# A change to a kernel

A Trainium2 kernel in Tile. Each change is traced through the code before it is run; then its result is given, and at the end why.

## The inputs

From the reference program:

~~~python
D_MODEL = 1024
BATCH = 1
SEQ = 2048
DEPTH = 1
HEAD_DIM = 64
GLA_WIDTH = 3 * D_MODEL // 8
HGRN_WIDTH = 3 * D_MODEL // 8
MLSTM_WIDTH = D_MODEL - GLA_WIDTH - HGRN_WIDTH
GLA_HEADS = GLA_WIDTH // HEAD_DIM
GLA_DK = HEAD_DIM // 2
GLA_GATE_RANK = 16
GLA_GATE_TAU = 16.0
HGRN_HEADS = HGRN_WIDTH // HEAD_DIM
HGRN_DK = HEAD_DIM
MLSTM_HEADS = MLSTM_WIDTH // HEAD_DIM
MLSTM_CONV = 4
D_FF = 4 * D_MODEL
CHUNK = 64
EPS = 1e-6
IN_SPLITS = (GLA_HEADS * GLA_DK, GLA_HEADS * GLA_DK, GLA_WIDTH, GLA_GATE_RANK, GLA_WIDTH,
             HGRN_HEADS * HGRN_DK, HGRN_HEADS * HGRN_DK, HGRN_WIDTH, HGRN_WIDTH,
             2 * MLSTM_WIDTH, MLSTM_WIDTH, MLSTM_HEADS, MLSTM_HEADS, MLSTM_WIDTH)
D_IN = sum(IN_SPLITS)
IN_OFFSETS = tuple(int(o) for o in np.cumsum(IN_SPLITS)[:-1])
kernel_name = 'hybrid_gla_hgrn2_mlstm_adaln_trunk'
_first_inputs = setup_inputs
_narrow_inputs = setup_inputs
~~~

The reference program's inputs, by name, type and shape:

~~~text
x: float32 [1, 2048, 1024]
c: float32 [1, 1024]
w_ada: float32 [1, 1024, 6144]
b_ada: float32 [1, 6144]
norm_mix: float32 [1, 1024]
norm_mlp: float32 [1, 1024]
w_in: float32 [1, 1024, 3736]
gla_w_gate: float32 [1, 16, 192]
gla_b_gate: float32 [1, 192]
gla_norm: float32 [1, 64]
hgrn_lb_logits: float32 [1, 384]
hgrn_norm: float32 [1, 64]
mlstm_conv: float32 [1, 4, 512]
mlstm_gate_b: float32 [1, 8]
mlstm_norm: float32 [1, 256]
w_out: float32 [1, 1024, 1024]
w_ff1: float32 [1, 1024, 4096]
w_ff2: float32 [1, 4096, 1024]
final_norm: float32 [1024]
~~~

## The kernel

This version passes the check below. Parts that the changes do not touch are left out, as marked.

~~~python
import numpy as np
from contextlib import ExitStack
import concourse.bass as bass
from concourse import mybir
F32 = mybir.dt.float32
F32R = mybir.dt.float32r
AF = mybir.ActivationFunctionType
ALU = mybir.AluOpType
AX = mybir.AxisListType
PSUM = bass.MemoryType.PSUM
DRAM = bass.MemoryType.DRAM
P = 128
S = 2048
D = 1024
KT = D // P
TQ = 512
NQ = S // TQ
EPS = 1e-6
NEG = -1e30
GW, HW_, MW = 384, 384, 256
OFF = {}
_o = 0
# ... lines 23 to 27 left out
D_IN = _o
GROUPS = [("f", (("hf", 0, 384),)),
# ... lines 30 to 37 left out
GN = [sum(e - b for _, b, e in g) for _, g in GROUPS]
class _K:
    pass
def _chain(gens):
    for g in gens:
        yield from g
def _layout(inp):
# ... lines 45 to 58 left out
    gains = np.concatenate([np.tile(f("gla_norm")[0], 6), np.tile(f("hgrn_norm")[0], 6),
# ... lines 60 to 78 left out
PC_C, PC_B, PC_NM, PC_NF, PC_FN, PC_G, PC_CV = 0, 8, 56, 64, 72, 80, 88
def trunk(ctx, tc, I, out, stage=9):
    nc = tc.nc
    V, A, G, T = nc.vector, nc.scalar, nc.gpsimd, nc.tensor
# ... lines 83 to 85 left out
    pool = lambda name, bufs=1, **k: ctx.enter_context(tc.tile_pool(name=name, bufs=bufs, **k))
# ... lines 87 to 90 left out
    mpx, ipx = ExitStack(), ExitStack()
    mpool = lambda name, bufs: mpx.enter_context(tc.tile_pool(name=name, bufs=bufs, side="right"))
    m1 = mpool("m1", 1)
    wp = pool("wp")
    ipool = ipx.enter_context(tc.tile_pool(name="ip", bufs=1))
    cst = cp.tile([P, 652], F32, name="cst")
# ... lines 97 to 101 left out
    pc = cp.tile([P, 104], F32, name="pc")
    dma(out=pc, in_=I["pc"])
    gateb = cp.tile([4, 2], F32, name="gateb")
    dma(out=gateb, in_=I["gateb"])
    wgate = cp.tile([17, 192], F32, name="wgate")
    dma(out=wgate, in_=I["wgate"])
    mod = cp.tile([P, 48], F32, name="mod")
    A1 = cp.tile([P, 16], F32, name="A1")
    cond = cp.tile([P, 8], F32, name="cond")
    epsb = cp.tile([P, 1], F32, name="epsb")
    V.memset(epsb, EPS)
    R = _K()
    R.zq = [dp.tile([TQ, 3, 576], F32, name=f"zq{q}") for q in range(NQ)]
    R.zv = [dp.tile([TQ, 1024], F32, name=f"zv{q}") for q in range(NQ)]
    R.zg = [dp.tile([TQ, 1024], F32, name=f"zg{q}") for q in range(NQ)]
    R.zm = [dp.tile([4, P, TQ], F32, name=f"zm{q}") for q in range(NQ)]
    gm = [cp.tile([P, 2, 128], F32, name=f"gm{i}") for i in range(NQ)]
# ... lines 119 to 121 left out
    def ahead():
        return tc.high_priority(offset=lead[0])
    def mm(ps, l, r, start, stop):
        T.matmul(out=ps, lhsT=l, rhs=r, start=start, stop=stop)
    def late():
        return tc.high_priority(offset=-LATE)
    def mm_late(ps, l, r, start, stop):
        with late():
            T.matmul(out=ps, lhsT=l, rhs=r, start=start, stop=stop)
    def tr_late(**k):
        with late():
            T.transpose(**k)
    def ln_exp(after):
        with tc.issue_after(after.ins):
            p_ = A.preload_act_table_set("natural_log_exp_and_others")
        return tc.issue_after(p_.ins)
    def split(hi, lo, src):
        A.copy(out=hi, in_=src)
        V.tensor_tensor(out=lo, in0=src, in1=hi.bitcast(F32), op=ALU.subtract)
    def weights(src, n, lp=None):
        with ahead():
            raw = wp.tile([P, 1024], F32, tag="raw", name="raw", bufs=2)
            r = raw[:, 0:n]
            dma(out=r, in_=src)
            wt = (lp or wp).tile([P, 2, 1024], F32R, tag="wt", name="wt", bufs=4 if lp else 3)
            split(wt[:, 0, 0:n], wt[:, 1, 0:n], r)
        return wt[:, :, 0:n]
    def ring():
        return wp.tile([P, 2, TQ], F32R, tag="ht", name="ht", bufs=10)
    def m5(shape=(P, TQ)):
        return wp.tile(list(shape), F32, tag="m5", name="m5", bufs=4)
    def stat(tag, bufs):
        return wp.tile([P, TQ], F32, tag=tag, name=tag, bufs=bufs)
    def modulate(hi, lo, src, rs, a_, b_):
        V.scalar_tensor_tensor(out=src, in0=src, scalar=a_, in1=rs, op0=ALU.mult, op1=ALU.mult)
        A.activation(out=hi, in_=src, func=AF.Identity, bias=b_)
        V.scalar_tensor_tensor(out=lo, in0=src, scalar=b_, in1=hi.bitcast(F32), op0=ALU.add, op1=ALU.subtract)
    def sq_acc(sm, src, first):
        if first:
            return A.activation(out=sm, in_=src, func=AF.Square)
        sq = m5()[:, 0:src.shape[-1]]
        last = A.activation(out=sq, in_=src, func=AF.Square)
        V.scalar_tensor_tensor(out=sm, in0=sm, scalar=EPS / 7 * KT, in1=sq, op0=ALU.add, op1=ALU.add)
        return last
    def newton(x, y, t, scale):
        V.tensor_scalar(out=x, in0=x, scalar1=scale, scalar2=EPS, op0=ALU.mult, op1=ALU.add)
        V.tensor_tensor(out=t, in0=y, in1=y, op=ALU.mult)
        V.scalar_tensor_tensor(out=t, in0=t, scalar=-0.5, in1=x, op0=ALU.mult, op1=ALU.mult)
        V.scalar_tensor_tensor(out=y, in0=t, scalar=1.5, in1=y, op0=ALU.add, op1=ALU.mult)
    def rstd(dst, sm, last):
        n = sm.shape[-1]
        ps = psd.tile([P, 512], F32, tag="psd", name="ps_ms")[:, 0:n]
        mm(ps, ones, sm, True, True)
        with ln_exp(last):
            A.activation(out=dst, in_=ps, func=AF.Ln, scale=1.0 / D)
            A.activation(out=dst, in_=dst, func=AF.Exp, scale=-0.5)
        V.tensor_tensor(out=sm, in0=dst, in1=dst, op=ALU.mult)
        V.scalar_tensor_tensor(out=sm, in0=ps, scalar=-0.5 / D, in1=sm, op0=ALU.mult, op1=ALU.mult)
        V.scalar_tensor_tensor(out=dst, in0=sm, scalar=1.5, in1=dst, op0=ALU.add, op1=ALU.mult)
    ada_tags, acc_tags = [], ["prod", "sdt", "alb"]
    def ada(m, o, n, slow=False):
        h, o_ = divmod(o, 512)
        kn, nt = 512 // n, n // P
        if slow:
            acc = stat("sm", 2)[:, 0:n]
        else:
            acc_tags.append(acc_tags.pop(0))
            acc = m1.tile([P, 512], F32, tag=acc_tags[-1], name="ada_acc")[:, 0:n]
        for k in range(0, KT, kn):
            if slow:
                w = m5((P, kn, n))
            else:
                ada_tags.append(ada_tags.pop(0))
                tag = ada_tags[-1]
                w = m1.tile([P, kn, n], F32, tag=tag, name="ada_w", bufs=3 if tag in ("blk", "zt") else 1)
            dma(out=w, in_=I["wada"][m, h, :, k:k + kn, o_:o_ + n])
            for j in range(k, k + kn):
                if j == 0:
                    V.tensor_scalar(out=acc, in0=w[:, 0, :], scalar1=cond[:, 0:1], scalar2=None, op0=ALU.mult)
                else:
                    V.scalar_tensor_tensor(out=acc, in0=w[:, j - k, :], scalar=cond[:, j:j + 1], in1=acc,
                                           op0=ALU.mult, op1=ALU.add)
            if slow and k % 2:
                yield
        yield
        psc = psm.tile([P, 512], F32, tag="psm", name="ps_ada")
        with tc.high_priority(offset=500):
            for j in range(nt):
                mm(psc[:, j:j + 1], acc[:, 128 * j:128 * j + 128], ones[:, 0:1], True, True)
        d = 8 * m + o // P
        V.tensor_tensor(out=mod[:, d:d + nt], in0=psc[:, 0:nt], in1=pc[:, PC_B + d:PC_B + d + nt], op=ALU.add)
        if m in (1, 4):
            oa, on = (o // P, PC_NM + o // P) if m == 1 else (8 + o // P, PC_NF + o // P)
            V.scalar_tensor_tensor(out=A1[:, oa:oa + nt], in0=mod[:, d:d + nt], scalar=1.0,
                                   in1=pc[:, on:on + nt], op0=ALU.add, op1=ALU.mult)
# ... lines 217 to 219 left out
    R.sd = [dp.tile([TQ, 576], F32, name=f"sd{q}") for q in range(NQ)]
    R.al = [dp.tile([4, 4, 128], F32, name=f"al{q}") for q in range(NQ)]
    R.zx = [dp.tile([P, KT, TQ], F32, name=f"zx{q}") for q in range(NQ)]
    SH = m1.tile([P, 3, 128], F32, name="SH")
    SG3 = m1.tile([P, 256], F32, name="SG3")
    SG4 = m1.tile([P, 128], F32, name="SG4")
    SC = m1.tile([P, 2, 130], F32, name="SC")
    zero = m1.tile([P, 384], F32R, name="zero")
    vaug = m1.tile([P, 4, 65], F32, name="vaug")
    mcar = m1.tile([4, 1], F32, name="mcar")
    Sd = m1.tile([P, 784], F32, name="Sd")
    for t_ in (SH, SG3, SG4, SC, mcar, Sd):
        G.memset(t_, 0.0)
    G.memset(vaug, 1.0)
    A.activation(out=zero, in_=cst[:, 0:384], func=AF.Copy, scale=0.0)
    def block_pass(q, s):
        o0, w0 = ((48 * s, 96), (48 * s, 96), (384, 48))[s]
        t = []
        for i in range(3):
            t.append(m1.tile([P, 16, 48], F32, tag="blk", name="blk", bufs=3))
            src = R.zq[q][:, i, o0:o0 + 4 * w0].rearrange("(b t) (g c) -> g b t c", t=16, c=w0)[:, :, :, 0:48]
            dma_m(out=t[i], in_=src)
        prod = m1.tile([P, 16, 48], F32, tag="prod", name="prod")
        sdt = Sd
        s49 = sdt.rearrange("p (j x) -> p j x", x=49)
        yield
        for d in range(16):
            n = 16 - d
            if d:
                V.tensor_tensor(out=t[1][:, 0:n, :], in0=t[1][:, 0:n, :], in1=t[2][:, d:16, :], op=ALU.mult)
            V.tensor_tensor(out=prod[:, 0:n, :], in0=t[1][:, 0:n, :], in1=t[0][:, d:16, :], op=ALU.mult)
            V.tensor_reduce(out=s49[:, 0:n, d:d + 33:16],
                            in_=prod[:, 0:n, :].rearrange("p j (u c) -> p j u c", c=16),
                            op=ALU.add, axis=AX.X)
            yield 0.15 * n + 0.2
        s48 = sdt[:, 0:768].rearrange("p (j x) -> p j x", x=48)
        for g in range(4):
            o = (6 * g + 3 * s) * 16 if s < 2 else 384 + 48 * g
            dma_m(out=R.sd[q][:, o:o + 48].rearrange("(b j) x -> b j x", j=16), in_=s48[32 * g:32 * g + 32])
        yield
    def gates(q):
        g = gm[q]
        li, y = g[:, 0, :], g[:, 1, :]
        w = lambda n, c=128: m1.tile([P, c], F32, tag="g_" + n, name="g_" + n)
        al, mt, b, be, lf, sm = w("al"), w("mt", 129), w("b"), w("be"), w("lf"), w("sm", 6)
        last = A.activation(out=al, in_=y, func=AF.Abs)
        V.tensor_scalar(out=lf, in0=y, scalar1=0.0, scalar2=None, op0=ALU.min)
        with ln_exp(last):
            A.activation(out=al, in_=al, func=AF.Exp, scale=-1.0)
            last = A.activation(out=al, in_=al, func=AF.Ln, bias=1.0)
        V.tensor_tensor(out=lf, in0=lf, in1=al, op=ALU.subtract)
        V.tensor_tensor_scan(out=b, data0=ones, data1=lf, initial=0.0, op0=ALU.mult, op1=ALU.add)
        V.memset(mt, 0.0)
        for n in range(4):
            r = slice(32 * n, 32 * n + 4)
            V.tensor_copy(out=mt[r, 0:1], in_=mcar if n == 0 else mt[32 * n - 32:32 * n - 28, 128:129])
            V.tensor_tensor_scan(out=mt[r, 1:129], data0=lf[r, :], data1=li[r, :], initial=mt[r, 0:1],
                                 op0=ALU.add, op1=ALU.max)
        V.tensor_copy(out=mcar, in_=mt[96:100, 128:129])
        yield
        V.tensor_tensor(out=al, in0=b, in1=mt[:, 1:129], op=ALU.subtract)
        V.tensor_tensor(out=be, in0=li, in1=b, op=ALU.subtract)
        for n in range(4):
            dma_m(out=R.al[q][n], in_=al[32 * n:32 * n + 4, :])
        ps = psm.tile([P, 512], F32, tag="psm", name="ps_g")
        tr = lambda i, t: tr_late(out=ps[:, 128 * i:128 * i + 128], in_=t, identity=ident)
        tr(0, be)
        V.tensor_tensor(out=sm[:, 0:1], in0=b[:, 127:128], in1=mt[:, 128:129], op=ALU.subtract)
        V.tensor_tensor(out=sm[:, 1:2], in0=sm[:, 0:1], in1=mt[:, 0:1], op=ALU.add)
        with ln_exp(last):
            A.activation(out=al, in_=al, func=AF.Exp, bias=mt[:, 0:1])
            A.activation(out=b, in_=mt[:, 1:129], func=AF.Exp, scale=-1.0)
            A.activation(out=lf, in_=be, func=AF.Exp, bias=sm[:, 0:1])
            A.activation(out=sm[:, 1:2], in_=sm[:, 1:2], func=AF.Exp)
        V.tensor_scalar(out=lf, in0=lf, scalar1=0.125, scalar2=None, op0=ALU.mult)
        V.tensor_scalar(out=sm[:, 2:6], in0=cst[:, 648:652], scalar1=sm[:, 1:2], scalar2=None, op0=ALU.mult)
        yield
        for i, t in ((1, al), (2, b), (3, lf)):
            tr(i, t)
        gT = m1.tile([P, 4, 4, 4], F32, tag="gT", name="gT", bufs=2)
        V.tensor_copy(out=gT, in_=ps.rearrange("p (i n x) -> p i n x", i=4, n=4)[:, :, :, 0:4])
        ps = psm.tile([P, 512], F32, tag="psm", name="ps_sc")
        for pr in range(2):
            mm_late(ps[:, 4 * pr:4 * pr + 4], cst[:, 392 + 128 * pr:520 + 128 * pr], sm[:, 2:6], True, True)
        sc = m1.tile([P, 2, 4], F32, tag="sc", name="sc", bufs=2)
        V.tensor_copy(out=sc, in_=ps[:, 0:8].rearrange("p (a c) -> p a c", a=2))
        R.gT, R.sc = gT, sc
        yield
    rows = lambda n: slice(128 * n, 128 * n + 128)
    def load_zt(q, n, L):
        L.zt = []
        for i in range(3):
            t = m1.tile([P, 576], F32, tag="zt", name="zt", bufs=3)
            dma_m(out=t, in_=R.zq[q][rows(n), i])
            L.zt.append(t)
    def load_v(q, n, L):
        L.v = m1.tile([P, 1024], F32, tag="v", name="v")
        dma_m(out=L.v, in_=R.zv[q][rows(n)])
    def load_qk(q, n, L):
        L.qk = m1.tile([P, 4, 128], F32, tag="mqk", name="mqk_t")
        dma_m(out=L.qk, in_=R.zm[q].rearrange("c p t -> p c t")[:, :, rows(n)])
    def load_al(q, n, L):
        L.al = m1.tile([P, 4, 128], F32, tag="alb", name="alb")
        dma_m(out=L.al, in_=R.al[q][n][None].to_broadcast([P, 4, 128]))
    def load_sd(q, n, L):
        L.sd = m1.tile([P, 576], F32, tag="sdt", name="sdt")
        dma_m(out=L.sd, in_=R.sd[q][rows(n)])
    def load_g(q, n, L):
        L.g = m1.tile([P, 1024], F32, tag="gate", name="gate")
        dma_m(out=L.g, in_=R.zg[q][rows(n)])
    def chunk(q, n, L, N):
        nxt = (lambda f: f(q, n + 1, N)) if N else (lambda f: None)
        pt = lambda nm: psm.tile([P, 512], F32, tag="psm", name=nm)
        X = m1.tile([P, 15, 128], F32, tag="X", name="X")
# ... lines 334 to 342 left out
        Q, K, F = X[:, 0:5, :], X[:, 5:10, :], X[:, 10:15, :]
        Tt = m1.tile([P, 640], F32, tag="Tt", name="Tt")
# ... lines 345 to 364 left out
        Q128 = m1.tile([P, 5, 128], F32, tag="Q128", name="Q128")
        K128 = m1.tile([P, 5, 128], F32, tag="K128", name="K128")
        t16 = Tl.rearrange("p (n h) -> p n h", h=2)
        Qv, Kv, Q32v = bl(Q, 16), bl(K, 16), bl(Q32, 16)
        K16 = m1.tile([P, 20, 16], F32, tag="K16", name="K16")
        K64 = m1.tile([P, 5, 64], F32, tag="K64", name="K64")
        Q64 = m1.tile([P, 5, 64], F32, tag="Q64", name="Q64")
# ... lines 372 to 394 left out
        last = A.copy(out=Q128[:, :, 0:32], in_=Q32[:, :, 0:32])
# ... lines 396 to 418 left out
        kw = m1.tile([P, 4, 64], F32, tag="sq", name="kw")
# ... lines 420 to 422 left out
        dsum = m1.tile([P, 12, 16], F32, tag="dsum", name="dsum")
# ... lines 424 to 427 left out
        td = m1.tile([P, 12, 8, 16], F32, tag="tm", name="td")
# ... lines 429 to 434 left out
        hi_ = m1.tile([P, 4, 65], F32, tag="hi_", name="hi_")
# ... lines 436 to 453 left out
        st = m1.tile([P, 56], F32, tag="st40", name="st40")
        den, mu, ss, rs = st[:, 0:4], st[:, 4:8], st[:, 8:24], st[:, 24:40]
# ... lines 456 to 464 left out
        sq = m1.tile([P, 6, 64], F32, tag="sq", name="sq")
# ... lines 466 to 471 left out
        for hs in ((0, 2, 4), (1, 3, 5), (6,), (7,), (8, 10), (9, 11)):
# ... lines 473 to 494 left out
        ku = m1.tile([P, 640], F32, tag="ku", name="ku")
# ... lines 496 to 514 left out
        sq = m1.tile([P, 6, 64], F32, tag="sq", name="sq")
# ... lines 516 to 536 left out
        sq = m1.tile([P, 6, 64], F32, tag="sq", name="sq")
        last = A.activation(out=sq, in_=pog[:, 0:384].rearrange("p (h c) -> p h c", c=64), func=AF.Square)
# ... lines 539 to 546 left out
    def chunk_out(q, n, L):
        pt = lambda nm: psm.tile([P, 512], F32, tag="psm", name=nm)
        poh, pog, h_, rs = L.parts
        hv = lambda t, o, k: t[:, o:o + 64 * k].rearrange("p (h c) -> p h c", c=64)
        mx = m1.tile([P, 1024], F32, tag="tm", name="mx")
# ... lines 552 to 573 left out
    def both(a, b):
        its = [a, b]
        while its:
            for g in list(its):
                try:
                    yield next(g)
                except StopIteration:
                    its.remove(g)
    def mix(q):
        Ls = [_K() for _ in range(4)]
        for f in (load_zt, load_qk, load_v):
            f(q, 0, Ls[0])
        yield from gates(q)
        load_al(q, 0, Ls[0])
        load_sd(q, 0, Ls[0])
        tail = iter(())
        for n in range(4):
            yield from both(chunk(q, n, Ls[n], Ls[n + 1] if n < 3 else None), tail)
            tail = chunk_out(q, n, Ls[n])
        yield from tail
    PASSES = ((0, 0), (0, 1), (1, 0))
    hist = cp.tile([P, 4, 3], F32, name="hist")
    V.memset(hist, 0.0)
    lb = ipool.tile([P, 2, 384], F32, name="lb")
    glT = ipool.tile([17, TQ], F32, name="glT")
    V.memset(glT, 1.0)
    def lower_bound():
        lbw = cp.tile([P, 4, 3], F32, name="lbw")
        lbd = dp.tile([2, 384], F32, name="lbd")
        dma_m(out=lbw[:, 0, :], in_=I["lbr"].rearrange("o (p j) -> (o p) j", p=P))
        V.tensor_tensor(out=lbw[:, 1, :], in0=lbw[:, 0, :], in1=lbw[:, 0, :], op=ALU.subtract)
        A.activation(out=lbw[:, 1, :], in_=lbw[:, 1, :], func=AF.Exp)
        V.reciprocal(out=lbw[:, 2, :], in_=lbw[:, 1, :])
        V.tensor_tensor(out=lbw[:, 0, :], in0=lbw[:, 1, :], in1=lbw[:, 2, :], op=ALU.mult)
        V.tensor_tensor(out=lbw[:, 2, :], in0=lbw[:, 0, :], in1=lbw[:, 0, :], op=ALU.subtract)
        V.tensor_scalar(out=lbw[:, 3, :], in0=lbw[:, 2, :], scalar1=-1.0, scalar2=1.0, op0=ALU.mult, op1=ALU.add)
        dma_m(out=lbd.rearrange("a (p j) -> p a j", p=P), in_=lbw[:, 2:4, :])
        dma_m(out=lb, in_=lbd[None].to_broadcast([P, 2, 384]))
    def load_x(q, k):
        xk = m5()
        dma(out=xk, in_=I["xq"][q, k])
        return xk
    def h_stats(xs):
        sm = stat("sm", 2)
        for k in range(KT):
            last = sq_acc(sm, xs(k), k == 0)
        rs = stat("rs", 1)
        rstd(rs, sm, last)
        return rs
    def h_k(k, xk, rs):
        ht = ring()
        modulate(ht[:, 0], ht[:, 1], xk, rs, A1[:, k:k + 1], mod[:, k:k + 1])
        return ht
    def inproj(q, hts, nxt):
        zq, zv, zg = R.zq[q], R.zv[q], R.zg[q]
        st_ = lambda n, tag="st", bufs=3: ipool.tile([P, n], F32, tag=tag, name=tag, bufs=bufs)
        def silu(out, src):
            A.activation(out=out, in_=src, func=AF.Sigmoid)
            V.tensor_tensor(out=out, in0=src, in1=out, op=ALU.mult)
        def conv(ct, src):
            raw = st_(515, "cvr", 2)
            V.tensor_copy(out=raw[:, 0:3], in_=hist[:, ct, :])
            A.copy(out=raw[:, 3:515], in_=src)
            V.tensor_copy(out=hist[:, ct, :], in_=raw[:, 512:515])
            y = st_(512)
            cw = lambda t: pc[:, PC_CV + 4 * ct + t:PC_CV + 4 * ct + t + 1]
            A.activation(out=y, in_=raw[:, 0:512], func=AF.Copy, scale=cw(0))
            for t in range(1, 4):
                V.scalar_tensor_tensor(out=y, in0=raw[:, t:t + 512], scalar=cw(t), in1=y,
                                       op0=ALU.mult, op1=ALU.add)
            A.activation(out=raw[:, 0:512], in_=y, func=AF.Sigmoid)
            V.tensor_tensor(out=y, in0=y, in1=raw[:, 0:512], op=ALU.mult)
            dma_s(out=R.zm[q][ct], in_=y)
        def evac(kind, ti, ps, n):
            r = slice(128 * ti, 128 * ti + 128)
            if kind == "conv":
                return conv(ti, ps)
            s_ = st_(n)
            if kind == "f":
# ... lines 653 to 657 left out
                V.tensor_tensor(out=k_, in0=k_, in1=lb[:, 1, :], op=ALU.mult)
                dma_s(out=zq[r, 2, 0:384], in_=s_)
                dma_s(out=zq[r, 1, 0:384], in_=k_)
            elif kind == "q":
                silu(s_[:, 0:384], ps[:, 24:408])
                V.tensor_copy(out=s_[:, 384:408], in_=ps[:, 0:24])
                gate_in(q, ti, s_[:, 384:408])
                dma_s(out=zq[r, 0, 0:384], in_=s_[:, 0:384])
            elif kind == "gqk":
                A.activation(out=s_[:, 0:192], in_=ps[:, 0:192], func=AF.Copy, scale=float(32 ** -0.5))
                A.copy(out=s_[:, 192:384], in_=ps[:, 192:384])
                dma_s(out=zq[r, 0:2, 384:576], in_=s_.rearrange("p (a c) -> p a c", a=2))
            elif kind == "m":
                A.activation(out=s_[:, 0:256], in_=ps[:, 0:256], func=AF.Sigmoid)
# ... lines 672 to 674 left out
            elif kind in ("hi", "gv"):
                A.copy(out=s_, in_=ps[:, 0:n])
                o = 384 if kind == "hi" else 0
                dma_s(out=zv[r, o:o + n], in_=s_)
            else:
                if kind == "hout":
                    A.activation(out=s_, in_=ps[:, 0:n], func=AF.Sigmoid)
                else:
                    silu(s_, ps[:, 0:n])
                o = 384 if kind == "hout" else 0
                dma_s(out=zg[r, o:o + n], in_=s_)
        def part(g, c0, n, ps, kk):
            kind = GROUPS[g][0]
            w = weights(I[f"wg{g}"][:, 2 * kk:2 * kk + 2, c0:c0 + n], 2 * n).rearrange("p a (k n) -> p a k n", k=2)
            for ti in range(len(ps)):
                for k2 in range(2):
                    k = 2 * kk + k2
                    t = slice(128 * ti, 128 * ti + 128)
                    for i, (a, b) in enumerate(PASSES):
                        first, fin = k == 0 and i == 0, k == KT - 1 and i == 2
                        if kind == "conv":
                            mm(ps[ti], w[:, b, k2, t], hts[k][:, a, :], first, fin)
                        else:
                            mm(ps[ti][:, :n], hts[k][:, a, t], w[:, b, k2, :], first, fin)
                if kk == 3:
                    with ahead():
                        evac(kind, ti + c0 // 128, ps[ti], n)
                if q:
                    pump(6 * n / 2400)
        banks = lambda n, pl=psd, tag="psd": [pl.tile([P, 512], F32, tag=tag, name="ps_ip") for _ in range(n)]
        work = [[(g, 0, GN[g], 4, psd, "psd")] for g in range(len(GROUPS))]
        if q == 0:
            work[0].append((2, 0, 384, 3, psm, "psm"))
            work[2] = [(2, 384, 128, 1, psd, "psd")]
        for g, items in enumerate(work):
            last = g == len(GROUPS) - 1 and q < NQ - 1
            if last:
                rs = nxt.pop()
            pss = [banks(nb, pl, tag) for _, _, _, nb, pl, tag in items]
            for kk in range(4):
                if last and kk == 1:
                    nxt.extend([h_k(k, load_x(q + 1, k), rs) for k in range(2)])
                for it, ps in zip(items, pss):
                    part(it[0], it[1], it[2], ps, kk)
                if g == 3 and kk == 0 and q < NQ - 1:
                    nxt.append(h_stats(lambda k: load_x(q + 1, k)))
                yield
            if GROUPS[g][0] == "q":
                gla_gate(q)
        if last:
            nxt.extend([h_k(k, load_x(q + 1, k), rs) for k in range(2, KT)])
    def gate_in(q, ti, sm):
        r = slice(32 * ti, 32 * ti + 4)
        ps = psm.tile([P, 512], F32, tag="psm", name="ps_gt")
        T.transpose(out=ps[0:16, 0:128], in_=sm[:, 0:16], identity=ident)
        T.transpose(out=ps[0:4, 128:256], in_=sm[:, 16:20], identity=ident)
        T.transpose(out=ps[0:4, 256:384], in_=sm[:, 20:24], identity=ident)
        A.copy(out=glT[0:16, 128 * ti:128 * ti + 128], in_=ps[0:16, 0:128])
        for i in range(2):
            V.tensor_scalar(out=gm[q][r, i, :], in0=ps[0:4, 128 + 128 * i:256 + 128 * i],
                            scalar1=gateb[:, i:i + 1], scalar2=None, op0=ALU.add)
    def gla_gate(q):
        ga = [ipool.tile([P, 2, 192], F32, tag="st", name="ga", bufs=3) for _ in range(2)]
        gn = [ipool.tile([P, 2, 192], F32, tag="cvr", name="gn", bufs=2) for _ in range(2)]
        for tp in range(2):
            ps = psm.tile([P, 512], F32, tag="psm", name="ps_gl")
            for ti in range(2):
                t = 2 * tp + ti
                mm(ps[:, 192 * ti:192 * ti + 192], glT[:, 128 * t:128 * t + 128], wgate, True, True)
            pv = ps[:, 0:384].rearrange("p (a c) -> p a c", a=2)
            last = A.activation(out=ga[tp], in_=pv, func=AF.Abs)
            V.tensor_scalar(out=gn[tp], in0=pv, scalar1=0.0, scalar2=None, op0=ALU.min)
        with ln_exp(last):
            for tp in range(2):
                A.activation(out=ga[tp], in_=ga[tp], func=AF.Exp, scale=-1.0)
            for tp in range(2):
                A.activation(out=ga[tp], in_=ga[tp], func=AF.Ln, bias=1.0)
                V.tensor_tensor(out=gn[tp], in0=gn[tp], in1=ga[tp], op=ALU.subtract)
            for tp in range(2):
                A.activation(out=gn[tp], in_=gn[tp], func=AF.Exp, scale=1.0 / 16)
                dma_s(out=R.zq[q][256 * tp:256 * tp + 256, 2, 384:576].rearrange("(a p) c -> p a c", p=P), in_=gn[tp])
    R.x1 = [dp.tile([P, KT, TQ], F32, name=f"x1{q}") for q in range(NQ)]
    def outproj_in(q):
        mt = []
        for c in range(KT):
            raw = m5()
            dma_m(out=raw, in_=R.zx[q][:, c, :])
            mt.append(ring())
            split(mt[c][:, 0], mt[c][:, 1], raw)
        return mt
    def outproj(q, mt):
        sm = stat("sm", 2)
        for dt in range(KT):
            xr = load_x(q, dt)
            w = weights(I["wo"][dt].rearrange("p c n -> p (c n)"), 1024)
            ps = psd.tile([P, 512], F32, tag="psd", name="ps_op")
            for c in range(KT):
                for i, (a, b) in enumerate(PASSES):
                    mm(ps, w[:, b, 128 * c:128 * c + 128], mt[c][:, a], c == 0 and i == 0, c == KT - 1 and i == 2)
                if c % 2:
                    pump(1.3)
            with ahead():
                V.scalar_tensor_tensor(out=xr, in0=ps, scalar=mod[:, 16 + dt:17 + dt], in1=xr,
                                       op0=ALU.mult, op1=ALU.add)
                last = sq_acc(sm, xr, dt == 0)
                dma(out=R.x1[q][:, dt, :], in_=xr)
        return sm, last
    def ffn_in(q, sm, last):
        rs = stat("rs", 1)
        rstd(rs, sm, last)
        h2 = []
        for k in range(KT):
            t = m5()
            dma_m(out=t, in_=R.x1[q][:, k, :])
            h2.append(ring())
            modulate(h2[k][:, 0], h2[k][:, 1], t, rs, A1[:, 8 + k:9 + k], mod[:, 24 + k:25 + k])
        return h2
    def f1(fp, h2, ft):
        w = weights(I["w1"][ft].rearrange("p c n -> p (c n)"), 1024)
        hd = fp.tile([P, 2, TQ], F32R, tag="hd", name="hd", bufs=5)
        ps = psd.tile([P, 512], F32, tag="psd", name="ps_f1")
        for k in range(KT):
            for i, (a, b) in enumerate(PASSES):
                mm(ps, w[:, b, 128 * k:128 * k + 128], h2[k][:, a], k == 0 and i == 0, k == KT - 1 and i == 2)
            if k % 2:
                pump(1.3)
        with ahead():
            r = m5()
            A.activation(out=r, in_=ps, func=AF.Relu)
            A.activation(out=hd[:, 0], in_=r, func=AF.Square)
            A.activation(out=r, in_=r, func=AF.Square)
            V.tensor_tensor(out=hd[:, 1], in0=r, in1=hd[:, 0].bitcast(F32), op=ALU.subtract)
        return hd
    def w2_parts(b, dp_, lp=None):
        return weights(I["w2"][b, dp_].rearrange("p d f n -> p (d f n)"), 1024, lp)
    def f2_tile(hds, b, acc, w, dt, c):
        n = c.stop - c.start
        ps = psd.tile([P, 512], F32, tag="psd", name="ps_f2")[:, 0:n]
        for f in range(4):
            for i, (a, k) in enumerate(PASSES):
                o = 512 * (dt % 2) + 128 * f
                mm(ps, w[:, k, o:o + 128], hds[f][:, a, c], f == 0 and i == 0, f == 3 and i == 2)
            if f % 2 and b < 7:
                pump(1.3)
        with ahead():
            V.scalar_tensor_tensor(out=acc[:, dt, c], in0=ps, scalar=mod[:, 40 + dt:41 + dt],
                                   in1=acc[:, dt, c], op0=ALU.mult, op1=ALU.add)
    ALL = slice(0, TQ)
    def f2(fp, hds, b, acc, hook=None):
        for dp_ in range(4):
            w = w2_parts(b, dp_)
            for dt in (2 * dp_, 2 * dp_ + 1):
                f2_tile(hds, b, acc, w, dt, ALL)
                if hook and dt == 0:
                    hook()
    def final(q, acc, rs, c=ALL, nd=4):
        for dt in range(KT):
            V.scalar_tensor_tensor(out=acc[:, dt, c], in0=acc[:, dt, c],
                                   scalar=pc[:, PC_FN + dt:PC_FN + dt + 1], in1=rs,
                                   op0=ALU.mult, op1=ALU.mult)
            if dt % nd == nd - 1:
                dma(out=out[q, :, dt - nd + 1:dt + 1, c], in_=acc[:, dt - nd + 1:dt + 1, c])
    def f2_last(lp, hds, acc):
        ws = [w2_parts(7, dp_, lp) for dp_ in range(4)]
        cs = [slice(256 * h, 256 * h + 256) for h in range(2)]
        sm, rs = ([lp.tile([P, 256], F32, name=f"{n}{h}") for h in range(2)] for n in ("sm", "rs"))
        last = [None, None]
        for h in range(2):
            for dt in range(KT):
                f2_tile(hds, 7, acc, ws[dt // 2], dt, cs[h])
                sq = sq_acc(sm[h], acc[:, dt, cs[h]], dt == 0)
                if dt < KT - 1:
                    last[h] = sq
                if h == 1 and dt == 1:
                    rstd(rs[0], sm[0], last[0])
                    final(NQ - 1, acc, rs[0], cs[0])
        rstd(rs[1], sm[1], last[1])
        final(NQ - 1, acc, rs[1], cs[1], 2)
    prog = _K()
    prog.ready, prog.blocks, prog.mixed, prog.nb, prog.nm = 0, 0, 0, 0, 0
    def all_blocks():
        for q in range(NQ):
            for s_ in range(3):
                for c in block_pass(q, s_):
                    prog.nb += 1
                    yield c
            prog.blocks = q + 1
    def all_mixes():
        for q in range(NQ):
            for c in mix(q):
                prog.nm += 1
                yield c
            prog.mixed = q + 1
    bg_, mg = all_blocks(), all_mixes()
    credit = [0.0]
    NB, NM = 54, 107
    CB, CM = 75.6, 85.6
    DUE = (448, 802, 1176, 1550)
    prog.us = prog.spent = 0.0
    def step():
        can_b = prog.blocks < prog.ready
        can_m = prog.mixed < prog.blocks
        if can_b and can_m:
            can_m = prog.nb / NB - 1 - prog.mixed >= (prog.nm / NM - prog.mixed) * RUN
        g = mg if can_m else bg_ if can_b else None
        if g is None:
            return 1e9
        c = next(g, None)
        return 0.8 if c is None else c
    def pump(us):
        prog.us += us
        need = [(CB * min(q + 1 + RUN, NQ) + CM * (q + 1) - prog.spent) / max(DUE[q] - SLACK[q] - prog.us, 8.0)
                for q in range(prog.mixed, NQ)]
        credit[0] = min(credit[0] + us * min(max(need, default=0.0), 1.0), 8.0)
        while credit[0] > 0:
            c = step()
            if c > 1e6:
                credit[0] = 0.0
            else:
                credit[0] -= c
                prog.spent += c
    def finish(q):
        while prog.mixed <= q:
            prog.spent += step()
    xs = []
    for tag, n in (("X", 3), ("tm", 3), ("v", 2)):
        t = m1.tile([P, n, TQ], F32, tag=tag, name="x0")
        for i in range(n):
            dma(out=t[:, i, :], in_=I["xq"][0, len(xs)])
            xs.append(t[:, i, :])
    rs = h_stats(lambda k: xs[k])
    lower_bound()
    hts = []
    ada_tags[:] = ["blk", "zt", "mqk", "Q128", "K128", "ku", "Tt", "gate"] + ["blk", "zt"] * 2
    def start(o, n):
        g1, g0 = ada(1, o, n), ada(0, o, n)
        next(g1)
        next(g0)
        next(g1)
        next(g0)
    start(0, 256)
    bg = [ada(m, o, 512, True) for m in (2, 4, 3, 5) for o in (0, 512)]
    bg = _chain(bg)
    for q in range(NQ):
        nxt = []
        it = inproj(q, hts, nxt)
        n = 0
        while True:
            if q == 0 and n < 4:
                hts += [h_k(k, xs[k], rs) for k in (2 * n, 2 * n + 1)]
            if q == 0 and n >= 16 and n % BG[0] == 0 or q and n % BG[1] == 0 and n < 34:
                next(bg, None)
            if next(it, it) is it:
                break
            if q == 0 and n < 3:
                start(256 * n + 256, 256)
            elif n == 3:
                lead[0] = AHEAD
            n += 1
        if q == NQ - 2:
            for _ in bg:
                pass
        hts = nxt
        prog.ready = q + 1
        if stage == 1:
            return R
    ipx.close()
    fp = ctx.enter_context(tc.tile_pool(name="fp", bufs=1))
    finish(0)
    sm = outproj(0, outproj_in(0))
    h2 = ffn_in(0, *sm)
    hds = []
    for q in range(NQ):
        acc = fp.tile([P, KT, TQ], F32, tag="acc", name="acc")
        for k in range(0, KT, 4):
            dma_m(out=acc[:, k:k + 4, :], in_=R.x1[q][:, k:k + 4, :])
        hds += [f1(fp, h2, ft) for ft in range(len(hds), 4)]
        for b in range(7):
            nh = [f1(fp, h2, 4 * b + 4)]
            f2(fp, hds, b, acc)
            nh += [f1(fp, h2, 4 * b + 4 + i) for i in range(1, 4)]
            hds = nh
        nx = []
        hook = None
        if q < NQ - 1:
            finish(q + 1)
            sm1 = outproj(q + 1, outproj_in(q + 1))
            hook = lambda: nx.append(ffn_in(q + 1, *sm1))
        if q == NQ - 1:
            f2_last(lp, hds, acc)
            break
        f2(fp, hds, 7, acc, hook)
        h2 = nx[0]
        hds = [f1(fp, h2, ft) for ft in range(FQ)]
        sm = stat("sm", 2)
        for dt in range(KT):
            last = sq_acc(sm, acc[:, dt, :], dt == 0)
        rs = stat("rs", 1)
        rstd(rs, sm, last)
        final(q, acc, rs)
        if q == NQ - 2:
            mpx.close()
            lp = ctx.enter_context(tc.tile_pool(name="lp", bufs=1, side="right"))
    return R
SLACK = (20, 60, 60, 60)
AHEAD = 60
LATE = 20
RUN = 0.2
BG = (4, 2)
FQ = 2
_OUT_SHAPE = (4, P, KT, TQ)
def kernel(**inputs):
    import concourse.bacc as _bacc
    import concourse.tile as _tile
    from concourse.bass_utils import run_bass_kernel_spmd as _run
    nc = _bacc.Bacc("TRN2", target_bir_lowering=False, num_devices=1)
    arrays = _layout(inputs)
    I = {n: nc.dram_tensor(n, a.shape, mybir.dt.from_np(a.dtype), kind="ExternalInput").ap()
         for n, a in arrays.items()}
    out = nc.dram_tensor("out", _OUT_SHAPE, F32, kind="ExternalOutput").ap()
    with _tile.TileContext(nc) as tc:
        with ExitStack() as ctx:
            trunk(ctx, tc, I, out)
    r = _run(nc, [arrays], core_ids=[0])
    o = r.results[0]["out"]
    return np.ascontiguousarray(o.transpose(0, 3, 2, 1).reshape(1, S, D))
~~~

## The check

Each version is built for the chip and then run in the instruction-level simulator with its race detector on. The run must end, and the outputs must be finite and agree with the reference within bounds. A version can fail by a data race, a semaphore race, a deadlock, NaN or inf, wrong values, a read of memory that it has not written, or a refusal by the build. The simulator fills memory that was never written with NaN and refuses most reads of bytes that still belong to an earlier tile. Tile gives a tile its slot at its first write; tiles of one tag take their slots in the order in which the code first writes them, while other ready work may be reordered; a deadlock over slots is found when the kernel is built. The race detector takes semaphore waits and drains, with what follows from them, as order. Queue order serves between TensorE's matmuls and transposes, except in the row-tile case below; on another engine it does not order a compute instruction's write after an earlier compute instruction's read, whatever the distance. It also counts as data races, when nothing orders them, two engines on one PSUM bank and 32-partition quadrant, reads included; two matmuls from different row tiles of one tiling mode into one bank and quadrant; and two Pool instructions in which different Q7 cores both read or both write the same 16 partitions, the cores being counted from each operand's start partition. A wait on an engine's compute instruction covers its earlier compute instructions. Most reads of SBUF or PSUM bytes last written under another tensor's name are refused, padding included.

## Change 1, to the kernel above

~~~diff
--- before.py
+++ after.py
@@ -156,10 +156,10 @@
         V.scalar_tensor_tensor(out=src, in0=src, scalar=a_, in1=rs, op0=ALU.mult, op1=ALU.mult)
         A.activation(out=hi, in_=src, func=AF.Identity, bias=b_)
         V.scalar_tensor_tensor(out=lo, in0=src, scalar=b_, in1=hi.bitcast(F32), op0=ALU.add, op1=ALU.subtract)
-    def sq_acc(sm, src, first):
+    def sq_acc(sm, src, first, over=False):
         if first:
             return A.activation(out=sm, in_=src, func=AF.Square)
-        sq = m5()[:, 0:src.shape[-1]]
+        sq = src if over else m5()[:, 0:src.shape[-1]]
         last = A.activation(out=sq, in_=src, func=AF.Square)
         V.scalar_tensor_tensor(out=sm, in0=sm, scalar=EPS / 7 * KT, in1=sq, op0=ALU.add, op1=ALU.add)
         return last
@@ -233,16 +233,18 @@
     G.memset(vaug, 1.0)
     A.activation(out=zero, in_=cst[:, 0:384], func=AF.Copy, scale=0.0)
     def block_pass(q, s):
-        o0, w0 = ((48 * s, 96), (48 * s, 96), (384, 48))[s]
+        c0 = (lambda g: 96 * g + 48 * s) if s < 2 else (lambda g: 384 + 48 * g)
         t = []
         for i in range(3):
             t.append(m1.tile([P, 16, 48], F32, tag="blk", name="blk", bufs=3))
-            src = R.zq[q][:, i, o0:o0 + 4 * w0].rearrange("(b t) (g c) -> g b t c", t=16, c=w0)[:, :, :, 0:48]
-            dma_m(out=t[i], in_=src)
+            for g in range(4):
+                src = R.zq[q][:, i, c0(g):c0(g) + 48].rearrange("(b t) c -> b t c", t=16)
+                dma_m(out=t[i][32 * g:32 * g + 32], in_=src)
         prod = m1.tile([P, 16, 48], F32, tag="prod", name="prod")
         sdt = Sd
         s49 = sdt.rearrange("p (j x) -> p j x", x=49)
-        yield
+        prog.loaded = prog.us + LOAD
+        yield 0.0
         for d in range(16):
             n = 16 - d
             if d:
@@ -620,6 +622,17 @@
         rs = stat("rs", 1)
         rstd(rs, sm, last)
         return rs
+    def h_stats_slow(q, res):
+        sm = stat("sm", 2)
+        x = []
+        for k in range(0, KT + 2, 2):
+            x += [load_x(q, i) for i in range(k, min(k + 2, KT))]
+            for i in range(max(k - 2, 0), k):
+                last = sq_acc(sm, x[i], i == 0, True)
+            yield
+        rs = stat("rs", 1)
+        rstd(rs, sm, last)
+        res.append(rs)
     def h_k(k, xk, rs):
         ht = ring()
         modulate(ht[:, 0], ht[:, 1], xk, rs, A1[:, k:k + 1], mod[:, k:k + 1])
@@ -702,6 +715,7 @@
                 if q:
                     pump(6 * n / 2400)
         banks = lambda n, pl=psd, tag="psd": [pl.tile([P, 512], F32, tag=tag, name="ps_ip") for _ in range(n)]
+        hs = None
         work = [[(g, 0, GN[g], 4, psd, "psd")] for g in range(len(GROUPS))]
         if q == 0:
             work[0].append((2, 0, 384, 3, psm, "psm"))
@@ -716,8 +730,10 @@
                     nxt.extend([h_k(k, load_x(q + 1, k), rs) for k in range(2)])
                 for it, ps in zip(items, pss):
                     part(it[0], it[1], it[2], ps, kk)
-                if g == 3 and kk == 0 and q < NQ - 1:
-                    nxt.append(h_stats(lambda k: load_x(q + 1, k)))
+                if 4 * g + kk == STATS and q < NQ - 1:
+                    hs = h_stats_slow(q + 1, nxt)
+                if hs:
+                    next(hs, None)
                 yield
             if GROUPS[g][0] == "q":
                 gla_gate(q)
@@ -754,18 +770,40 @@
                 A.activation(out=gn[tp], in_=gn[tp], func=AF.Exp, scale=1.0 / 16)
                 dma_s(out=R.zq[q][256 * tp:256 * tp + 256, 2, 384:576].rearrange("(a p) c -> p a c", p=P), in_=gn[tp])
     R.x1 = [dp.tile([P, KT, TQ], F32, name=f"x1{q}") for q in range(NQ)]
-    def outproj_in(q):
+    def spare(spec, src):
+        ts = []
+        for tag, n, bufs in spec:
+            t = m1.tile([P, n, TQ], F32, tag=tag, name="spare", bufs=bufs)
+            ts += [t[:, i, :] for i in range(n)]
+        for k, t in enumerate(ts):
+            dma_m(out=t, in_=src(k))
+        return ts
+    SPARE_Z = (("X", 3, 1), ("tm", 3, 1), ("v", 2, 1))
+    SPARE_X = (("gate", 2, 1), ("Q128", 1, 1), ("K128", 1, 1), ("ku", 1, 1), ("zt", 1, 3), ("zt", 1, 3), ("zt", 1, 3))
+    def outproj_in(q, lp=None):
         mt = []
+        if lp is None:
+            raws = spare(SPARE_Z, lambda c: R.zx[q][:, c, :])
         for c in range(KT):
-            raw = m5()
-            dma_m(out=raw, in_=R.zx[q][:, c, :])
-            mt.append(ring())
+            if lp is None:
+                raw = raws[c]
+            else:
+                raw = lp.tile([P, TQ], F32, tag="raw", name="raw", bufs=4)
+                dma_m(out=raw, in_=R.zx[q][:, c, :])
+            if lp is None:
+                mt.append(ring())
+            else:
+                if c % 2 == 0:
+                    two = lp.tile([P, 2, 1024], F32R, tag="wt", name="mt", bufs=4)
+                mt.append(two[:, c % 2].rearrange("p (a t) -> p a t", a=2))
             split(mt[c][:, 0], mt[c][:, 1], raw)
         return mt
-    def outproj(q, mt):
+    def outproj(q, mt, lp=None):
         sm = stat("sm", 2)
+        prog.hold = lp is None
+        xs = spare(SPARE_X, lambda k: I["xq"][q, k]) if lp is None else None
         for dt in range(KT):
-            xr = load_x(q, dt)
+            xr = xs[dt] if xs else load_x(q, dt)
             w = weights(I["wo"][dt].rearrange("p c n -> p (c n)"), 1024)
             ps = psd.tile([P, 512], F32, tag="psd", name="ps_op")
             for c in range(KT):
@@ -778,16 +816,20 @@
                                        op0=ALU.mult, op1=ALU.add)
                 last = sq_acc(sm, xr, dt == 0)
                 dma(out=R.x1[q][:, dt, :], in_=xr)
-        return sm, last
-    def ffn_in(q, sm, last):
+        return xs, sm, last
+    def ffn_in(q, xs, sm, last, lp=None):
         rs = stat("rs", 1)
         rstd(rs, sm, last)
         h2 = []
         for k in range(KT):
-            t = m5()
-            dma_m(out=t, in_=R.x1[q][:, k, :])
-            h2.append(ring())
+            if xs:
+                t = xs[k]
+            else:
+                t = lp.tile([P, TQ], F32, tag="raw", name="raw", bufs=4)
+                dma_m(out=t, in_=R.x1[q][:, k, :])
+            h2.append(ring() if lp is None else lp.tile([P, 2, TQ], F32R, name=f"h2_{k}"))
             modulate(h2[k][:, 0], h2[k][:, 1], t, rs, A1[:, 8 + k:9 + k], mod[:, 24 + k:25 + k])
+        prog.hold = False
         return h2
     def f1(fp, h2, ft):
         w = weights(I["w1"][ft].rearrange("p c n -> p (c n)"), 1024)
@@ -827,13 +869,24 @@
                 f2_tile(hds, b, acc, w, dt, ALL)
                 if hook and dt == 0:
                     hook()
-    def final(q, acc, rs, c=ALL, nd=4):
+    def final(q, acc, rs, c=ALL, nd=2):
         for dt in range(KT):
             V.scalar_tensor_tensor(out=acc[:, dt, c], in0=acc[:, dt, c],
                                    scalar=pc[:, PC_FN + dt:PC_FN + dt + 1], in1=rs,
                                    op0=ALU.mult, op1=ALU.mult)
             if dt % nd == nd - 1:
                 dma(out=out[q, :, dt - nd + 1:dt + 1, c], in_=acc[:, dt - nd + 1:dt + 1, c])
+    def final_steps(q, acc):
+        sm = stat("sm", 2)
+        for dt in range(KT):
+            last = sq_acc(sm, acc[:, dt, :], dt == 0)
+            if dt % 4 == 3:
+                yield
+        rs = stat("rs", 1)
+        rstd(rs, sm, last)
+        yield
+        final(q, acc, rs)
+        yield
     def f2_last(lp, hds, acc):
         ws = [w2_parts(7, dp_, lp) for dp_ in range(4)]
         cs = [slice(256 * h, 256 * h + 256) for h in range(2)]
@@ -865,15 +918,17 @@
                 prog.nm += 1
                 yield c
             prog.mixed = q + 1
+            yield 0.0
     bg_, mg = all_blocks(), all_mixes()
     credit = [0.0]
     NB, NM = 54, 107
-    CB, CM = 75.6, 85.6
-    DUE = (448, 802, 1176, 1550)
-    prog.us = prog.spent = 0.0
+    CB, CM = 73.2, 85.6
+    DUE = (448, 802, 1176, LAST)
+    prog.us = prog.spent = prog.loaded = 0.0
+    prog.hold = False
     def step():
-        can_b = prog.blocks < prog.ready
-        can_m = prog.mixed < prog.blocks
+        can_b = prog.blocks < prog.ready and prog.us >= prog.loaded
+        can_m = prog.mixed < prog.blocks and not prog.hold
         if can_b and can_m:
             can_m = prog.nb / NB - 1 - prog.mixed >= (prog.nm / NM - prog.mixed) * RUN
         g = mg if can_m else bg_ if can_b else None
@@ -895,7 +950,11 @@
                 prog.spent += c
     def finish(q):
         while prog.mixed <= q:
-            prog.spent += step()
+            c = step()
+            if c > 1e6:
+                prog.loaded = prog.us
+            else:
+                prog.spent += c
     xs = []
     for tag, n in (("X", 3), ("tm", 3), ("v", 2)):
         t = m1.tile([P, n, TQ], F32, tag=tag, name="x0")
@@ -943,45 +1002,49 @@
     finish(0)
     sm = outproj(0, outproj_in(0))
     h2 = ffn_in(0, *sm)
-    hds = []
+    acc = fp.tile([P, KT, TQ], F32, name="acc")
+    tail = iter(())
     for q in range(NQ):
-        acc = fp.tile([P, KT, TQ], F32, tag="acc", name="acc")
-        for k in range(0, KT, 4):
-            dma_m(out=acc[:, k:k + 4, :], in_=R.x1[q][:, k:k + 4, :])
-        hds += [f1(fp, h2, ft) for ft in range(len(hds), 4)]
+        hds = []
+        for ft in range(4):
+            hds.append(f1(fp, h2, ft))
+            next(tail, None)
+        for k in range(0, KT, 2):
+            dma_m(out=acc[:, k:k + 2, :], in_=R.x1[q][:, k:k + 2, :])
         for b in range(7):
             nh = [f1(fp, h2, 4 * b + 4)]
+            if q == NQ - 2 and b == EARLY + 1:
+                h2n = ffn_in(NQ - 1, *sm1, lp)
             f2(fp, hds, b, acc)
             nh += [f1(fp, h2, 4 * b + 4 + i) for i in range(1, 4)]
             hds = nh
-        nx = []
+            if q == NQ - 2 and b == EARLY:
+                finish(NQ - 1)
+                mpx.close()
+                lp = ctx.enter_context(tc.tile_pool(name="lp", bufs=1, side="right"))
+                sm1 = outproj(NQ - 1, outproj_in(NQ - 1, lp), lp)
         hook = None
-        if q < NQ - 1:
-            finish(q + 1)
-            sm1 = outproj(q + 1, outproj_in(q + 1))
-            hook = lambda: nx.append(ffn_in(q + 1, *sm1))
         if q == NQ - 1:
             f2_last(lp, hds, acc)
             break
+        if q < NQ - 2:
+            finish(q + 1)
+            sm1 = outproj(q + 1, outproj_in(q + 1))
+            nx = []
+            hook = lambda: nx.append(ffn_in(q + 1, *sm1))
         f2(fp, hds, 7, acc, hook)
-        h2 = nx[0]
-        hds = [f1(fp, h2, ft) for ft in range(FQ)]
-        sm = stat("sm", 2)
-        for dt in range(KT):
-            last = sq_acc(sm, acc[:, dt, :], dt == 0)
-        rs = stat("rs", 1)
-        rstd(rs, sm, last)
-        final(q, acc, rs)
-        if q == NQ - 2:
-            mpx.close()
-            lp = ctx.enter_context(tc.tile_pool(name="lp", bufs=1, side="right"))
+        h2 = nx[0] if hook else h2n
+        tail = final_steps(q, acc)
     return R
 SLACK = (20, 60, 60, 60)
 AHEAD = 60
+EARLY = 5
+LAST = 1480
+STATS = 14
+LOAD = 10.0
 LATE = 20
 RUN = 0.2
 BG = (4, 2)
-FQ = 2
 _OUT_SHAPE = (4, P, KT, TQ)
 def kernel(**inputs):
     import concourse.bacc as _bacc
~~~

### Trace

Step 1. The hunks in order.
- `sq_acc` gains `over`, squaring in place instead of into an `m5` tile.
- `block_pass` replaces one DMA per `blk` tile by four 32-partition DMAs, sets `prog.loaded`, and yields 0.0.
- `h_stats_slow` spreads the statistics of quarter q+1 over several yields (tags m5, sm, rs, psd).
- `inproj` starts it at `4 * g + kk == STATS`.
- `spare` places z and x in m1 tags X, tm, v, gate, Q128, K128, ku, zt. `outproj_in`, `outproj` and `ffn_in` take `lp`.
- `final` uses pairs, and `final_steps` is a generator.
- `all_mixes` gains a yield. `step` and `finish` use `loaded` and `hold`.
- The main loop uses one `acc`, and closes m1 and opens `lp` at q=2, b=5.

Step 2. `block_pass` indices. Old s=1: columns 48..431 split as (g, 96), first 48 kept, so the start is 96g+48. New: `96 * g + 48 * s`, equal. s=2: 384+48g, last end 576, inside 576. Rows 512 = 32·16, so each source is [32,16,48], matching `t[i][32 * g:32 * g + 32]`. All 128 partitions are written before the d=0 product, and Tile orders each tile's DMAs before the reads of that tile.

Step 3. Can the `loaded` gate loop for ever? In `pump`, 0.0 leaves credit alone, but the next `step` has `can_b` false until `us` reaches `loaded`; it takes a mix step or returns 1e9, which zeroes credit. In `finish`, 1e9 sets `prog.loaded = prog.us`, so the next pass can take a block. This also needs `hold` false. `outproj` sets it and `ffn_in` clears it: finish(0) precedes both; finish(1) and finish(2) follow the hook of the previous quarter (or the initial `ffn_in`); finish(3) at q=2 follows the hook of q=1. No endless loop.

Step 4. `h_stats_slow`, k = 0,2,4,6,8. k=0 loads 0,1. k=2 loads 2,3 and squares 0,1. k=4 loads 4,5, with 0,1 already squared in the trace. k=8 loads nothing and squares 6,7. The sixth `next` does `rstd` and `res.append(rs)`. Calls occur at index 14 to 19, so rs exists at group 4, kk=3. The `n < 34` limit and the column total of 3736 fit nine groups (384, 408, 384, 512, 512, four of 384), so `nxt.pop()` comes at index 32. The first square writes `sm` whole. In-place squaring destroys only loaded copies; `h_k` gets fresh ones by `load_x`.

Step 5. Does the longer-lived `sm` clash with slow `ada`, also on `stat("sm", 2)`? At q=1 and 2 the background runs at n=14, 16, 18: three steps, while one slow ada takes about six. At most the old accumulator ends and a second begins. The second waits only for the first, whose matmul is already traced. At a yield two x tiles of m5 are unsquared, and each ada step consumes its own two w tiles. No cycle is visible; `rs` has one slot, and its old readers were traced at the end of the previous inproj.

Step 6. Spare sizes. X 1920 floats against 1536; tm 12·8·16 = 1536 against 1536; v 1024 against 1024; gate 1024 against 1024; Q128, K128, ku 640 against 512; zt 576 against 512, bufs 3 as in `load_zt`. Both specs give eight tiles, and no tag grows.

Step 7. Could a mix have live tiles in those tags when the spares are taken? The new `yield 0.0` after `prog.mixed = q + 1` stops `finish` before the next mix's `load_zt`. Could pumping already have started it? mix(q+1) needs blocks q+1 complete. The pacing aims at 1.2 block quarters ahead when a mix ends, leaving about 0.8·73.2 = 58 units of block work. From target to outproj are 20, 60 and 39 µs at rates near 0.5, 0.45 and 0.47, which is 10, 27 and 18 units. So mix(q+1) has not begun. During `outproj`, `hold` leaves only blocks, with tags blk and prod and the tile Sd, none of them spare.

Step 8. Reuse of `xs`. `outproj` writes `xr` in place, squares it into m5 and DMAs it to x1; `ffn_in` then modulates the same tile. The DMA's read and the vector overwrite are ordered by Tile through the tile's access history. The value equals what was reloaded before. Mixes resume only after these reads are traced. The ring holds ten: the eight old h2 have had their last `f1` (ft=31) traced before `outproj_in`, and mt is used up before the new h2.

Step 9. The early close. After finish(3), `mixed` and `blocks` are 4, so later pumps touch no m1 tile. Space of lp: wt 4·8192 = 32768; raw 4·2048 = 8192; h2_0..7 8·4096 = 32768; sm0, sm1, rs0, rs1 4·1024 = 4096; total 77824 bytes.

Step 10. Against the m1 region it replaces. Constants SH to Sd 9888; blk 9216; prod 3072; g_ tags 2624; gT and sc 576; zt 6912; v 4096; mqk and alb 4096; sdt 2304; gate 4096; X 7680; Tt 2560; Q128 and K128 5120; K16, K64, Q64 3840; sq 1536; dsum 768; tm 6144; hi_ 1056; st40 224; ku 2560. The sum is 78368, without omitted tiles. That exceeds 77824, and m1 stands beside the same cp, wp and fp (one acc, five hd), so lp fits.

Step 11. lp data. `two[:, c % 2]` is [P,1024], viewed as [P,2,512]; each half is written by `split` before its matmul. Four pair tiles fill tag wt, and the later `ws` have the same shape and follow the last mt read. `sm1` is (None, sm, last), so `ffn_in(NQ-1, *sm1, lp)` binds correctly and reads x1[3], already written. h2n has its own slots, so quarter 2's ring stays intact through b=6. The operands are F32R as in the ring.

Step 12. Single `acc`. Four `next(tail)` calls run squares 0-3, squares 4-7, `rstd`, and `final`; only then do the DMAs load `acc` from x1[q]. On q=0 the tail is empty. The sm of outproj(q+1) was consumed in `ffn_in` earlier. The b=7 `f2` precedes the tail. The output DMA reads acc before the reload, tracked by Tile. `hds = []` is right, since the last four were consumed.

Step 13. Omitted lines (_layout, ada, chunk, chunk_out, evac, inproj) carry no deciding change that is visible. The riskiest new access is the spares taking mix tags; it is closed by `can_m = prog.mixed < prog.blocks and not prog.hold` with the `yield 0.0` after `prog.mixed = q + 1`. The next is lp's size, closed by 77824 against at least 78368. No fault was found, so the forecast is a pass.

Verdict before the run: it passes the check (chance of passing: 86 in 100).

### Result

The version passed the check.

## Why change 1 passed

A near version deadlocked:

~~~text
DeadlockException: Deadlock detected!
Tile alb_9171 (needed by I-9172, InstDMACopy from kernel.py::325) is waiting for a slot of tag 'alb' (without tag= or offset=, a tile's tag is its name) of pool 'm1' (bufs=1); all of that tag's slots are held by alb_8886.
Tile spare_7963 (needed by I-7970, InstDMACopy from kernel.py::779) is waiting for a slot of tag 'v' of pool 'm1' (bufs=1); all of that tag's slots are held by v_7577.
Tile wt_8129 (needed by I-8130, InstTensorCopy from kernel.py::139) is waiting for a slot of tag 'wt' (without tag= or offset=, a tile's tag is its name) of pool 'wp' (bufs=3); all of that tag's slots are held by wt_8014, wt_8050, wt_8088.
[cut]
~~~

From that version to this one:

~~~diff
--- before.py
+++ after.py
@@ -801,4 +801,5 @@
     def outproj(q, mt, lp=None):
         sm = stat("sm", 2)
+        prog.hold = lp is None
         xs = spare(SPARE_X, lambda k: I["xq"][q, k]) if lp is None else None
         for dt in range(KT):
@@ -829,4 +830,5 @@
             h2.append(ring() if lp is None else lp.tile([P, 2, TQ], F32R, name=f"h2_{k}"))
             modulate(h2[k][:, 0], h2[k][:, 1], t, rs, A1[:, 8 + k:9 + k], mod[:, 24 + k:25 + k])
+        prog.hold = False
         return h2
     def f1(fp, h2, ft):
@@ -917,4 +919,5 @@
                 yield c
             prog.mixed = q + 1
+            yield 0.0
     bg_, mg = all_blocks(), all_mixes()
     credit = [0.0]
@@ -923,7 +926,8 @@
     DUE = (448, 802, 1176, LAST)
     prog.us = prog.spent = prog.loaded = 0.0
+    prog.hold = False
     def step():
         can_b = prog.blocks < prog.ready and prog.us >= prog.loaded
-        can_m = prog.mixed < prog.blocks
+        can_m = prog.mixed < prog.blocks and not prog.hold
         if can_b and can_m:
             can_m = prog.nb / NB - 1 - prog.mixed >= (prog.nm / NM - prog.mixed) * RUN
~~~

The riskiest place is `spare`, which borrows the mix's single-slot tags. SPARE_Z must find no unfinished mix holding `v`, and SPARE_X must keep its tiles until `ffn_in` reads them.

`finish(q)` runs until `prog.mixed` exceeds q. In the near version, the `next` that set `prog.mixed = q + 1` went straight into `mix(q + 1)`, so `load_v` was traced before `outproj_in`. The message fits: `spare_7963` waits for the one `v` slot held by `v_7577`, very likely that early load. `v_7577` is freed by its `chunk`, traced later. That chunk also needs `Q128` and `K128`, which SPARE_X holds until `ffn_in`. `ffn_in` needs outproj's sums, which need all eight z tiles, including the waiting one. The full `wt` slots, held by weights for blocked matmuls, are a likely consequence. The `alb` wait's link is less clear.

`yield 0.0` after `prog.mixed = q + 1` stops the generator first. `not prog.hold` keeps later pumps from starting or advancing a mix until `ffn_in` has traced its reads. Each line without the other: not run. That tags are filled in code order comes from the check's text, and that a tile waits while the slot is held comes from the message; that a slot is released only after all its traced readers is inferred from how these fit.

On a chip. No chip run of this version is shown, and a pass in the simulator leaves that open.

The trace in hindsight. Step 7 decided it and named both protecting lines. Its claim that pumps had not begun mix(q+1) before `finish` rests on guessed rates ("near 0.5, 0.45 and 0.47"); `yield 0.0` also stops a pump's completing `next` from running on, but neither new line bars a later pump step before `outproj` from starting mix(q+1); that rests on blocks q+1 not being complete by then, and the passing build settles that for these constants only. Step 5's "one slow ada takes about six" fits: the yields at k = 1, 3, 5, 7 plus one more make five, and the matmul is traced on the sixth resume. Its conclusion stands. Step 4's nine groups and step 10's tile list lean partly on omitted lines; step 10's sum recounts to 78368 with 32-byte padding, against 77824 for `lp`. The pass settles the doubts on space, the single `acc` and the `sm` slots.

To carry over. When a generator-driven background phase shares single-slot tags with a borrowed buffer, check how far the `next` that reports completion runs on, and whether later pumps can restart the phase before the borrowed tiles' last reads are traced.
